# A change to a kernel

A Trainium2 kernel in Tile for eight cores. Each change is traced through the code before it is run; then its result is given, and at the end why.

## The inputs

From the reference program:

~~~python
D_MODEL = 2048
BATCH = 1
SEQ = 256
DEPTH = 1
CONV_DIM = D_MODEL
CONV_WIDTH = 3
GDN_K_HEADS = 16
GDN_V_HEADS = 32
GDN_K_DIM = D_MODEL // GDN_K_HEADS
GDN_V_DIM = D_MODEL // GDN_V_HEADS
GDN_QK_WIDTH = GDN_K_HEADS * GDN_K_DIM
GDN_V_WIDTH = GDN_V_HEADS * GDN_V_DIM
GDN_CONV_WIDTH = 4
GDN_CHUNK = 64
FOX_HEADS = 16
FOX_DIM = D_MODEL // FOX_HEADS
FOX_WIDTH = FOX_HEADS * FOX_DIM
Q_BLOCK = 128
D_FF = 4 * D_MODEL
LN_EPS = 1e-5
NORM_EPS = 1e-6
DEEPNORM_ALPHA = (2 * DEPTH) ** 0.25
DEEPNORM_BETA = (8 * DEPTH) ** -0.25
SPLIT_SIZES = (CONV_DIM, CONV_DIM, CONV_DIM,
               GDN_QK_WIDTH, GDN_QK_WIDTH, GDN_V_WIDTH, GDN_V_WIDTH,
               GDN_V_HEADS, GDN_V_HEADS,
               FOX_WIDTH, FOX_WIDTH, FOX_WIDTH, FOX_HEADS,
               D_MODEL, D_MODEL, D_MODEL)
IN_WIDTH = sum(SPLIT_SIZES)
kernel_name = 'hybrid_conv_gdn_fox_gated_merge_deepnorm_adaln'
~~~

The reference program's inputs, by name, type and shape, before any split over the cores:

~~~text
x: bfloat16 [1, 256, 2048]
c: bfloat16 [1, 2048]
w_ada: bfloat16 [1, 2048, 12288]
b_ada: bfloat16 [1, 12288]
w_in: bfloat16 [1, 2048, 26704]
conv_w: bfloat16 [1, 3, 2048]
gdn_conv_w: bfloat16 [1, 4, 6144]
gdn_a_log: bfloat16 [1, 32]
gdn_dt_bias: bfloat16 [1, 32]
gdn_norm_w: bfloat16 [1, 64]
fox_f_bias: bfloat16 [1, 16]
w_branch_a: bfloat16 [1, 2048, 2048]
w_branch_b: bfloat16 [1, 2048, 2048]
w_branch_c: bfloat16 [1, 2048, 2048]
w_o: bfloat16 [1, 2048, 2048]
ln1_g: bfloat16 [1, 2048]
ln1_b: bfloat16 [1, 2048]
w_ff1: bfloat16 [1, 2048, 8192]
w_ff2: bfloat16 [1, 8192, 2048]
ln2_g: bfloat16 [1, 2048]
ln2_b: bfloat16 [1, 2048]
~~~

## The kernel

This version passes the check below. Parts that the changes do not touch are left out, as marked.

~~~python
import numpy as np
import ml_dtypes
from concourse import mybir, bass
BF = mybir.dt.bfloat16
FP = mybir.dt.float32
ACT = mybir.ActivationFunctionType
ALU = mybir.AluOpType
AX = mybir.AxisListType
G8 = [list(range(8))]
ALPHA = 2.0 ** 0.25
LEVELS = [2, 4, 8, 16, 32, 64]
SEC = dict(cb=0, cc=2048, ch=4096, gq=6144, gk=8192, gv=10240, gz=12288, gate=14336,
           fq=14400, fk=16448, fv=18496, ff=20544, ma=20560, mb=22608, mc=24656)
def input_shard_spec():
    s = ("core_a", "core_b", "hbm")
    return {
        "w_branch_a": (None, None, s), "w_branch_b": (None, None, s), "w_branch_c": (None, None, s),
        "w_o": (None, None, s), "w_ff1": (None, None, s), "w_ff2": (None, s, None), "x": (None, None, s),
        "conv_w": (None, None, s), "gdn_a_log": (None, s), "gdn_dt_bias": (None, s),
        "fox_f_bias": (None, s), "ln1_g": (None, s), "ln1_b": (None, s),
    }
def _consts():
    i = np.arange(128)
    r, c = i[:, None], i[None, :]
    low1 = ((r // 2 == c // 2) & (r % 2 == 1) & (c % 2 == 0)).astype(np.float32)
    b = [np.eye(128), -low1, -low1.T]
    for n in LEVELS:
        m = ((r // (2 * n) == c // (2 * n)) & ((r // n) % 2 == 1) & ((c // n) % 2 == 0)).astype(np.float32)
        b.append(-m.T)
    b.append((r == c // 16) * 1.0)
    b += [np.zeros((128, 128)), r <= c, np.ones((128, 128))]
    for t in range(2):
        b.append((r // 2 == c // 16) & (r % 2 == t) & (r < 16))
    cb = np.stack(b, 1).astype(ml_dtypes.bfloat16)
    f = [r <= c, np.where(c >= r, 1e30, 0.0), np.where(c < r, -1e30, 0.0), np.where(c > r, -1e30, 0.0),
         (r % 16 == c % 16) / 2048.0, (r == c // 16) * 1.0]
    cf = np.stack(f, 1).astype(np.float32)
    return cb, cf
def kernel(tc, ins, outs):
    nc = tc.nc
    V, S, P, T = nc.vector, nc.scalar, nc.gpsimd, nc.tensor
    cbn, cfn = _consts()
    cb_d = nc.inline_tensor(cbn, name="cb_d")
    cf_d = nc.inline_tensor(cfn, name="cf_d")
    with tc.sbuf_pool(name="w", bufs=10) as wp, tc.sbuf_pool(name="k", bufs=1) as kp, tc.sbuf_pool(name="b", bufs=4) as bp, \
            tc.sbuf_pool(name="t", bufs=2) as tp, tc.psum_pool(name="mm", bufs=4) as mp, \
            tc.psum_pool(name="ms", bufs=3) as sp:
        crow = kp.tile([16, 128], BF, name="crow")
        nc.sync.dma_start(out=crow[:], in_=ins["c"][0, :].rearrange("(k p) -> k p", p=128))
        cft = kp.tile([128, 6, 128], FP, name="cft")
        TRI = cft[:, 0, :]
# ... lines 52 to 54 left out
        pidp = nc.gpsimd.partition_id()
        gate = [None]
        def behind(ins):
            if gate[0] is not None:
                tc.add_manual_dep(ins.ins, gate[0].ins.name,
                                  mybir.DependencyInfo(mybir.DependencyClass.Sync, mybir.DependencyReason.DATA), reason="exchange first")
            return ins
        def wslot(src, name):
            t = wp.tile([128, 16, 256], BF, name=name, tag="w")
            behind(nc.sync.dma_start(out=t[:], in_=src.rearrange("(kt p) c -> p kt c", p=128)))
            return t
        def mm_tile(name):
            return mp.tile([128, 512], FP, name=name, tag="mm")
        def big(name):
            return bp.tile([128, 4160], BF, name=name, tag="big")[:]
        def ms_tile(shape, dt, name):
            return sp.tile(shape, dt, name=name, tag="ms")
        def bc(ap, ax, shape):
            return ap.unsqueeze(ax).broadcast_to(shape)
        nstream = [0]
        def gather(dst, src, pat):
            nstream[0] += 1
            with tc.collective(replica_groups=G8, shared_outs=[dst], sems=1, stream=f"x{nstream[0]}") as cc:
                inc = cc.remote_dma_broadcast_einops(dst, src, remote_sem=cc.sems[0], repeat=pat)
                cc.wait_inc(cc.sems[0], inc, acquire=[dst])
        def alltoall(dst, src, pat):
            nstream[0] += 1
            with tc.collective(replica_groups=G8, shared_outs=[dst], sems=1, stream=f"x{nstream[0]}") as cc:
                inc = cc.remote_dma_broadcast_einops(dst, src, remote_sem=cc.sems[0], rearrange=pat)
                cc.wait_inc(cc.sems[0], inc, acquire=[dst])
        S.preload_act_table_set("natural_log_exp_and_others")
        w_ada = ins["w_ada"]
        def ada_src(s):
            return w_ada[0, :, bass.ds(pid * 256 + s * 2048, 256)]
        ada_t = [wp.tile([128, 16, 256], BF, name=f"ada{s}", tag="w") for s in range(2)]
        for hf in range(2):
# ... lines 91 to 93 left out
        w_in = ins["w_in"]
        def sec_slot(nm):
            return wslot(w_in[0, :, bass.ds(pid * 256 + SEC[nm], 256)], "w_" + nm)
        gk_src = w_in[0, :, bass.ds(pid * 256 + SEC["gk"], 256)].rearrange("(R t p) c -> t p R c", t=2, p=128)
        gk_slot = wp.tile([128, 2, 8, 256], BF, name="w_gk", tag="w")
        for t in range(2):
            nc.sync.dma_start(out=gk_slot[:, t], in_=gk_src[t])
        xsb = kp.tile([128, 2, 256], BF, name="xsb")
        S.dma_start(out=xsb[:], in_=ins["x"][0, :, :].rearrange("(n p) c -> p n c", p=128))
        vec = kp.tile([23, 256], BF, name="vec")
        gcst = kp.tile([128, 10], BF, name="gcst")
        normw = kp.tile([128, 64], BF, name="normw")
# ... lines 106 to 112 left out
        S.dma_start(out=gcst[:, 4:6], in_=ins["fox_f_bias"][0, :].partition_broadcast(128))
        S.dma_start(out=gcst[:, 6:10], in_=ins["gdn_a_log"][0, :].partition_broadcast(128))
        ones_b = kp.tile([128, 128], BF, name="ones_b")
        V.memset(ones_b[:], 1.0)
        onesf = kp.tile([128, 128], FP, name="onesf")
        V.memset(onesf[:], 1.0)
        ONESF = onesf[:]
        c128_b = kp.tile([128, 128], BF, name="c128_b")
        V.memset(c128_b[:], 128.0)
        kb = kp.tile([128, 4], FP, name="kb")
        for i, val in enumerate((1.0, 1e-6, 128e-6, 1e-5)):
            V.memset(kb[:, i:i + 1], val)
        ONE, E6, E6Q, E5 = (kb[:, i:i + 1] for i in range(4))
        idt = kp.tile([128, 128], BF, name="idt")
        P.affine_select(out=idt[:], in_=ones_b[:], compare_op=ALU.is_equal, fill=0.0, base=0, pattern=[[-1, 128]], channel_multiplier=1)
        ident = idt[:]
        wj = sp.tile([128, 512], FP, name="wj", tag="fx", bufs=1)
        def warm(n, src):
            for _ in range(n):
                T.matmul(wj[:, 0:src.free_size()], lhsT=ones_b[:], rhs=src, start=True, stop=True)
        def sigmoid(dst, src, p=128):
            S.activation(dst, src, ACT.Exp, scale=-1.0)
            S.activation(dst, dst, ACT.Ln, bias=ONE[0:p])
            S.activation(dst, dst, ACT.Exp, scale=-1.0)
        def rsqrt(dst, src, eps, scale=1.0):
            S.activation(dst, src, ACT.Ln, bias=eps, scale=scale)
            S.activation(dst, dst, ACT.Exp, scale=-0.5)
        cth = kp.tile([16, 128], FP, name="cth")
        sigmoid(cth[:], crow[:], 16)
        cact = kp.tile([16, 128], BF, name="cact")
        V.tensor_tensor(cact[:], cth[:], crow[:], op=ALU.mult)
        ps = ms_tile([128, 16], BF, "ct_ps")
        T.transpose(ps[:], cact[:], ident[0:16, 0:16])
        cT = kp.tile([128, 16], BF, name="cT")
# ... lines 147 to 151 left out
        xT = kp.tile([128, 2, 256], BF, name="xT")
        V.tensor_copy(xT[:], xps[:])
        vT = kp.tile([128, 2, 23], FP, name="vT")
        bT = kp.tile([128, 2, 6], FP, name="bT")
        for t in range(2):
            ps = ms_tile([128, 6], BF, "bt_ps")
            T.transpose(ps[:], vec[0:6, t * 128:(t + 1) * 128], ident[0:6, 0:6])
            V.tensor_copy(bT[:, t, :], ps[:])
        def col(t, i):
            return vT[:, t, i:i + 1]
        def ada_cols(slot, s, t, dst, add_one=False, split=False):
            ps = mm_tile("ada_ps")
            for kt in range(16):
                T.matmul(ps[:, 0:1], lhsT=slot[:, kt, t * 128:(t + 1) * 128], rhs=cT[:, kt:kt + 1],
                         start=kt == 0, stop=kt == 15)
            if add_one:
                V.tensor_scalar(dst, ps[:, 0:1], bT[:, t, s:s + 1], 1.0, op0=ALU.add, op1=ALU.add)
            else:
                V.tensor_scalar(dst, ps[:, 0:1], bT[:, t, s:s + 1], None, op0=ALU.add)
        mloc = kp.tile([128, 2, 2], FP, name="mloc")
# ... lines 172 to 181 left out
        uloc = kp.tile([128, 2, 256], BF, name="uloc")
# ... lines 183 to 190 left out
        with tc.collective(replica_groups=G8, shared_outs=[uT], sems=2, stream="x0") as cc:
            incs = [cc.remote_dma_broadcast_einops(uT[:, t], uloc[:, t, :], remote_sem=cc.sems[t], repeat="R p c -> S p R c") for t in range(2)]
            for t in range(2):
                cc.wait_inc(cc.sems[t], incs[t], acquire=[uT[:, t]])
        xloc = kp.tile([128, 2, 256], FP, name="xloc")
        V.tensor_scalar(xloc[:], xT[:], ALPHA, None, op0=ALU.mult)
        yga, ygc, ygb = (big(nm)[:, 0:4096].rearrange("p (R t c) -> p R t c", R=8, t=2) for nm in ("yga", "ygc", "ygb"))
        KTS = [2 * R for R in range(8)] + [2 * R + 1 for R in range(8)]
        def uk(kt):
            return uT[:, kt % 2, kt // 2, :]
        gate[0] = ul1
        CB16 = 7 + len(LEVELS)
        cbt = kp.tile([128, 9 + len(LEVELS), 128], BF, name="cbt")
        for t in range(2):
            ps = ms_tile([128, 23], BF, "vt_ps")
            T.transpose(ps[:], vec[:, t * 128:(t + 1) * 128], ident[0:23, 0:23])
            V.tensor_copy(vT[:, t, :], ps[:])
        def chan_mm(slot, t, rhs, name, n=256):
            ps = mm_tile(name)
            for kt in KTS:
                T.matmul(ps[:, 0:n], lhsT=slot[:, kt, t * 128:(t + 1) * 128], rhs=rhs(kt), start=kt == KTS[0], stop=kt == KTS[-1])
            return ps
        urhs = uk
        def gk_mm():
            pss = [mm_tile("gk") for _ in range(2)]
            for half in range(2):
                for t in range(2):
                    for R in range(8):
                        T.matmul(pss[t][:, 0:256], lhsT=gk_slot[:, half, R, t * 128:(t + 1) * 128], rhs=uT[:, half, R, :],
                                 start=half == 0 and R == 0, stop=half == 1 and R == 7)
            return pss
        def conv_silu(nm, row0, dst):
            pss = gk_mm() if nm == "gk" else None
            slot = None if nm == "gk" else sec_slot(nm)
            for t in range(2):
                ps = pss[t] if pss else chan_mm(slot, t, urhs, nm)
                acc = tp.tile([128, 256], FP, name="cacc", tag="cacc")
                S.activation(acc[:], ps[:, 0:256], ACT.Copy, scale=col(t, row0 + 3))
                for sft in (1, 2, 3):
                    V.scalar_tensor_tensor(acc[:, sft:256], ps[:, 0:256 - sft], col(t, row0 + 3 - sft), acc[:, sft:256],
                                           op0=ALU.mult, op1=ALU.add)
                th = tp.tile([128, 256], FP, name="cth2", tag="cth2")
                sigmoid(th[:], acc[:])
                V.tensor_tensor(dst[:, t, :], th[:], acc[:], op=ALU.mult)
        k2 = kp.tile([128, 2, 256], BF, name="k2")
        q2 = kp.tile([128, 2, 256], BF, name="q2")
        v2 = kp.tile([128, 2, 256], BF, name="v2")
        conv_silu("gk", 13, k2)
        conv_silu("gq", 9, q2)
        conv_silu("gv", 17, v2)
        wg = kp.tile([128, 16, 80], BF, name="wg")
        behind(nc.sync.dma_start(out=wg[:, :, 0:64], in_=w_in[0, :, 14336:14400].rearrange("(kt p) c -> p kt c", p=128)))
        behind(nc.sync.dma_start(out=wg[:, :, 64:80], in_=w_in[0, :, 20544:20560].rearrange("(kt p) c -> p kt c", p=128)))
        slot = sec_slot("gz")
        behind(nc.sync.dma_start(out=cft[:], in_=cf_d[:, :, :]))
        behind(nc.sync.dma_start(out=cbt[:], in_=cb_d[:, :, :]))
        behind(S.dma_start(out=normw[:], in_=ins["gdn_norm_w"][0, :].partition_broadcast(128)))
        gs = kp.tile([128, 2, 10], FP, name="gs")
        for n in range(2):
            ps = mm_tile("gate_ps")
            for kt in KTS:
                T.matmul(ps[:, 0:80], lhsT=uk(kt)[:, n * 128:(n + 1) * 128], rhs=wg[:, kt, :], start=kt == KTS[0], stop=kt == KTS[-1])
            V.tensor_copy(gs[:, n, 0:4], ps[:, bass.ds(pidv * 4, 4)])
            V.tensor_copy(gs[:, n, 4:8], ps[:, bass.ds(pidv * 4 + 32, 4)])
            V.tensor_copy(gs[:, n, 8:10], ps[:, bass.ds(pidv * 2 + 64, 2)])
        zs = kp.tile([128, 2, 4, 64], FP, name="zs")
        for n in range(2):
# ... lines 258 to 260 left out
            th = tp.tile([128, 256], FP, name="zth", tag="cth2")
            sigmoid(th[:], ps[:, 0:256])
            zz = tp.tile([128, 256], FP, name="zz", tag="cacc")
# ... lines 264 to 266 left out
        beta = kp.tile([128, 2, 4], FP, name="beta")
        sigmoid(beta[:], gs[:, :, 0:4])
        sx = kp.tile([128, 2, 6], FP, name="sx")
        V.tensor_tensor(sx[:], gs[:, :, 4:10], bc(gcst[:, 0:6], 1, [128, 2, 6]), op=ALU.add)
        V.tensor_scalar(sx[:, :, 4:6], sx[:, :, 4:6], -1.0, None, op0=ALU.mult)
        ab = kp.tile([128, 2, 6], FP, name="ab")
        S.activation(ab[:], sx[:], ACT.Abs)
        ey = kp.tile([128, 2, 6], FP, name="ey")
        S.activation(ey[:], ab[:], ACT.Exp, scale=-1.0)
        wv = kp.tile([128, 2, 6], FP, name="wv")
        V.tensor_scalar(wv[:], ey[:], 1.0, None, op0=ALU.add)
        dv = kp.tile([128, 2, 6], FP, name="dv")
        V.tensor_scalar(dv[:], wv[:], -1.0, None, op0=ALU.add)
        e0 = kp.tile([128, 2, 6], FP, name="e0")
# ... lines 281 to 284 left out
        lw = kp.tile([128, 2, 6], FP, name="lw")
# ... lines 286 to 288 left out
        spl = kp.tile([128, 2, 6], FP, name="spl")
        V.scalar_tensor_tensor(spl[:], sx[:], 0.0, lw[:], op0=ALU.max, op1=ALU.add)
        ea = kp.tile([128, 4], FP, name="ea")
        S.activation(ea[:], gcst[:, 6:10], ACT.Exp)
        V.scalar_tensor_tensor(spl[:, :, 0:4], spl[:, :, 0:4], -1.0, bc(ea[:], 1, [128, 2, 4]), op0=ALU.mult, op1=ALU.mult)
        ghl = kp.tile([128, 2, 2, 6], BF, name="ghl")
        V.tensor_copy(ghl[:, 0], spl[:])
        V.tensor_tensor(ghl[:, 1], spl[:], ghl[:, 0], op=ALU.subtract)
        g = kp.tile([128, 2, 4], FP, name="g")
        V.tensor_copy(g[:], spl[:, :, 0:4])
        ZB, TB = 4 + len(LEVELS), 5 + len(LEVELS)
        ps = ms_tile([128, 2, 8], FP, "gc_ps")
        T.matmul(ps[:, 0, :], lhsT=TRI, rhs=g[:], start=True, stop=True)
        T.matmul(ps[:, 1, :], lhsT=ONESF, rhs=g[:], start=True, stop=True)
        gcum = kp.tile([128, 2, 4], FP, name="gcum")
        V.tensor_copy(gcum[:], ps[:, 0, :].rearrange("p (n h) -> p n h", n=2))
        ngcum = kp.tile([128, 2, 4], FP, name="ngcum")
        V.tensor_scalar(ngcum[:], gcum[:], -1.0, None, op0=ALU.mult)
        ksd = kp.tile([128, 4], FP, name="ksd")
        V.tensor_tensor(ksd[:], ps[:, 1, 0:4], gcum[:, 0, :], op=ALU.subtract)
        S.activation(ksd[:], ksd[:], ACT.Exp)
        bge = kp.tile([128, 4], FP, name="bge")
        S.activation(bge[:], gcum[:, 1, :], ACT.Exp)
        V.tensor_tensor(bge[:], bge[:], beta[:, 1, :], op=ALU.mult)
        D = kp.tile([128, 2, 4, 128], BF, name="D")
        DT = kp.tile([128, 2, 4, 128], BF, name="DT")
        egb = kp.tile([128, 4, 128], BF, name="egb")
        for n in range(2):
# ... lines 317 to 321 left out
            t1 = tp.tile([128, 4, 128], FP, name="t1", tag="t1", bufs=3)
            V.tensor_tensor(t1[:], ps[:], bc(cft[:, 1, :], 1, [128, 4, 128]), op=ALU.add)
            t2 = tp.tile([128, 4, 128], FP, name="t2", tag="t1", bufs=3)
# ... lines 325 to 330 left out
        kn = kp.tile([128, 2, 256], BF, name="kn")
        qn = kp.tile([128, 2, 256], BF, name="qn")
        for src, dst, lw_, eps in ((k2, kn, ones_b, E6), (q2, qn, c128_b, E6Q)):
            sq = tp.tile([128, 2, 256], BF, name="sq", tag="sq")
# ... lines 335 to 337 left out
            rs = tp.tile([128, 2, 256], FP, name="rs", tag="t1", bufs=3)
            rsqrt(rs[:], ps[:], eps)
            V.tensor_tensor(dst[:], src[:], rs[:], op=ALU.mult)
        ktok = kp.tile([128, 2, 2, 128], BF, name="ktok")
        ps = ms_tile([128, 2, 2, 128], BF, "kt_ps")
# ... lines 343 to 346 left out
        ps = ms_tile([128, 2, 4, 64], BF, "vt2_ps")
# ... lines 348 to 350 left out
        Rv = kp.tile([128, 2, 4, 64], BF, name="Rv")
        V.tensor_tensor(Rv[:], ps[:], bc(beta[:], 3, [128, 2, 4, 64]), op=ALU.mult)
        Rw = kp.tile([128, 4, 128], BF, name="Rw")
        KS = kp.tile([128, 4, 128], BF, name="KS")
# ... lines 355 to 357 left out
        qdT = kp.tile([128, 2, 2, 128], BF, name="qdT")
        V.tensor_tensor(qdT[:], bc(qn[:, :, 128:256], 2, [128, 2, 2, 128]), egb[:].rearrange("p (j i) c -> p j i c", j=2), op=ALU.mult)
        INT = kp.tile([128, 2, 4, 128], BF, name="INT")
        Ys = []
        NL = {}
        X, Y = {}, {}
        for n in range(2):
# ... lines 365 to 370 left out
            L = kp.tile([128, 4, 128], BF, name=f"L{n}")
# ... lines 372 to 379 left out
            LT = kp.tile([128, 4, 128], BF, name=f"LT{n}")
            S.copy(LT[:], pt[:])
            X[n] = kp.tile([128, 4, 128], BF, name=f"X{n}")
            Y[n] = kp.tile([128, 4, 128], BF, name=f"Y{n}")
            V.tensor_tensor(X[n][:], L[:], bc(cbt[:, 1, :], 1, [128, 4, 128]), op=ALU.mult)
            V.tensor_tensor(X[n][:], X[n][:], bc(ident, 1, [128, 4, 128]), op=ALU.add)
            V.tensor_tensor(Y[n][:], LT[:], bc(cbt[:, 2, :], 1, [128, 4, 128]), op=ALU.mult)
            V.tensor_tensor(Y[n][:], Y[n][:], bc(ident, 1, [128, 4, 128]), op=ALU.add)
            for li in range(len(LEVELS)):
                NL[n, li] = kp.tile([128, 4, 128], BF, name=f"NL{n}_{li % 3}", tag=f"NL{n}_{li % 3}")
                P.tensor_tensor(NL[n, li][:], LT[:], bc(cbt[:, 3 + li, :], 1, [128, 4, 128]), op=ALU.mult)
        for li, b in enumerate(LEVELS):
            last = li == len(LEVELS) - 1
            def half(ap, e):
                return ap.rearrange("p h (k e b) -> p h k e b", e=2, b=b)[:, :, :, e, :]
            def packed(ps):
                return ps[:].rearrange("p h (k b) -> p h k b", b=b)
            for n in range(2):
                A = tp.tile([128, 4, 128], BF, name=f"A{n}", tag=f"A{n}")
                P.memset(A[:], 0.0)
                pa = ms_tile([128, 4, 64], FP, "a_ps")
                for h in range(4):
                    T.matmul(packed(pa)[:, h], lhsT=NL[n, li][:, h, :], rhs=half(X[n][:], 0)[:, h], start=True, stop=True)
                S.copy(half(A[:], 0), packed(pa))
                if not last:
# ... lines 405 to 412 left out
        o = kp.tile([128, 2, 4, 64], FP, name="o")
        ps = ms_tile([128, 4, 64], FP, "u0_ps")
        for h in range(4):
            T.matmul(ps[:, h, :], lhsT=Y[0][:, h, :], rhs=Rv[:, 0, h, :], start=True, stop=True)
        u0 = kp.tile([128, 4, 64], BF, name="u0")
        V.tensor_copy(u0[:], ps[:])
        ps = ms_tile([128, 4, 64], FP, "u1_ps")
        for h in range(4):
            T.matmul(ps[:, h, :], lhsT=Y[1][:, h, :], rhs=Rv[:, 1, h, :], start=True, stop=True)
        u1 = kp.tile([128, 4, 64], FP, name="u1")
        S.copy(u1[:], ps[:])
        ps = ms_tile([128, 4, 128], FP, "wT_ps")
        for h in range(4):
            T.matmul(ps[:, h, :], lhsT=Rw[:, h, :], rhs=Y[1][:, h, :], start=True, stop=True)
        wT = kp.tile([128, 4, 128], BF, name="wT", tag="kn")
        S.copy(wT[:], ps[:])
        ps = ms_tile([128, 4, 64], FP, "s1_ps")
        for h in range(4):
            T.matmul(ps[:, h, :], lhsT=KS[:, h, :], rhs=u0[:, h, :], start=True, stop=True)
        s1 = kp.tile([128, 4, 64], BF, name="s1")
        V.tensor_copy(s1[:], ps[:])
        ps = ms_tile([128, 4, 64], FP, "o0_ps")
# ... lines 435 to 437 left out
        ps = ms_tile([128, 4, 64], FP, "ws_ps")
        for h in range(4):
            T.matmul(ps[:, h, :], lhsT=wT[:, h, :], rhs=s1[:, h, :], start=True, stop=True)
        vn = kp.tile([128, 4, 64], BF, name="vn")
        V.tensor_tensor(vn[:], u1[:], ps[:], op=ALU.subtract)
        ps = ms_tile([128, 4, 64], FP, "oq_ps")
# ... lines 444 to 446 left out
        ps = ms_tile([128, 4, 64], FP, "oi_ps")
# ... lines 448 to 450 left out
        osq = kp.tile([128, 2, 4, 64], FP, name="osq")
        S.activation(osq[:], o[:], ACT.Square)
        oss = kp.tile([128, 8], FP, name="oss")
        V.tensor_reduce(oss[:], osq[:].rearrange("p n h v -> p (n h) v"), axis=AX.X, op=ALU.add)
        rsqrt(oss[:], oss[:], E6, 1.0 / 64)
        V.tensor_tensor(o[:], o[:], zs[:], op=ALU.mult)
        yb = kp.tile([128, 8, 64], BF, name="yb", tag="ktok")
        V.tensor_tensor(yb[:], o[:].rearrange("p n h v -> p (n h) v"), bc(oss[:], 2, [128, 8, 64]), op=ALU.mult)
        ps = ms_tile([128, 2, 256], BF, "yb_ps")
        for n in range(2):
            for t in range(2):
                T.transpose(ps[:, t, n * 128:(n + 1) * 128], yb[:, n * 4 + t * 2:n * 4 + t * 2 + 2, :].rearrange("p a b -> p (a b)"), ident)
        ybT = kp.tile([128, 2, 256], BF, name="ybT", tag="qn")
        V.tensor_copy(ybT[:], ps[:])
        gather(ygb[:], ybT[:], "R p t c -> S p R t c")
        fq = kp.tile([128, 2, 256], BF, name="fq", tag="k2")
        fk = kp.tile([128, 2, 256], BF, name="fk", tag="q2")
        fv = kp.tile([128, 2, 256], BF, name="fv", tag="v2")
        slot = sec_slot("fq")
        for t in range(2):
            ps = chan_mm(slot, t, urhs, "fq_ps")
            S.activation(fq[:, t, :], ps[:, 0:256], ACT.Copy, scale=128.0 ** -0.5)
        slot = sec_slot("fk")
        for t in range(2):
            ps = chan_mm(slot, t, urhs, "fk_ps")
            S.copy(fk[:, t, :], ps[:, 0:256])
        slot = sec_slot("fv")
        for n in range(2):
            ps = mm_tile("fv_ps")
            for kt in KTS:
                T.matmul(ps[:, 0:256], lhsT=uk(kt)[:, n * 128:(n + 1) * 128], rhs=slot[:, kt, :], start=kt == KTS[0], stop=kt == KTS[-1])
            S.copy(fv[:, n, :], ps[:, 0:256])
        MF = kp.tile([128, 2, 384], FP, name="MF")
        for j in range(2):
            ps = sp.tile([128, 256], FP, name="fb_ps", tag="fx", bufs=1)
            for n in range(2):
                for x in range(2):
                    T.matmul(ps[:], lhsT=ghl[:, x, n, 4 + j:5 + j].broadcast_to([128, 128]),
                             rhs=cbt[:, TB - n:TB + 2 - n, :].rearrange("p a b -> p (a b)"), start=n == 0 and x == 0, stop=n == 1 and x == 1)
            V.tensor_tensor(MF[:, j, 0:128], ps[:, 0:128], cft[:, 3, :], op=ALU.add)
            S.copy(MF[:, j, 128:256], ps[:, 0:128])
            V.tensor_tensor(MF[:, j, 256:384], ps[:, 128:256], cft[:, 3, :], op=ALU.add)
        ycT = kp.tile([128, 2, 256], BF, name="ycT")
        for j in range(2):
            ps = sp.tile([128, 384], FP, name="s_ps", tag="fx", bufs=1)
            T.matmul(ps[:, 0:128], lhsT=fq[:, j, 0:128], rhs=fk[:, j, 0:128], start=True, stop=True)
            T.matmul(ps[:, 128:384], lhsT=fq[:, j, 128:256], rhs=fk[:, j, :], start=True, stop=True)
            s_ = tp.tile([128, 512], FP, name="s_", tag="t1", bufs=3)[:, 0:384]
            V.tensor_tensor(s_[:], ps[:], MF[:, j, :], op=ALU.add)
            mx = tp.tile([128, 2], FP, name="mx", tag="mx")
# ... lines 501 to 503 left out
            pe = tp.tile([128, 384], BF, name="pe", tag="pe")
            sm = tp.tile([128, 2], FP, name="sm", tag="sm")
# ... lines 506 to 508 left out
            V.tensor_scalar(pe[:, 0:128], pe[:, 0:128], sm[:, 0:1], None, op0=ALU.mult)
            V.tensor_scalar(pe[:, 128:384], pe[:, 128:384], sm[:, 1:2], None, op0=ALU.mult)
            pt = sp.tile([128, 384], BF, name="pt_ps", tag="fx", bufs=1)
            for i in range(3):
                T.transpose(pt[:, i * 128:(i + 1) * 128], pe[:, i * 128:(i + 1) * 128], ident)
            pT = tp.tile([128, 512], BF, name="pT", tag="pT")
# ... lines 515 to 517 left out
            ps = sp.tile([128, 256], FP, name="fo_ps", tag="fx", bufs=1)
            T.matmul(ps[:], lhsT=fv[:, 0, j * 128:(j + 1) * 128], rhs=pT[:, 0:256], start=True, stop=False)
            T.matmul(ps[:], lhsT=fv[:, 1, j * 128:(j + 1) * 128], rhs=pT[:, 256:512], start=False, stop=True)
            S.copy(ycT[:, j, :], ps[:])
        gather(ygc[:], ycT[:], "R p t c -> S p R t c")
        cbs = kp.tile([128, 2, 256], FP, name="cbs")
        slot = sec_slot("cb")
        for t in range(2):
            ps = chan_mm(slot, t, urhs, "cb_ps")
            S.copy(cbs[:, t, :], ps[:, 0:256])
        ccs = kp.tile([128, 2, 256], FP, name="ccs")
        slot = sec_slot("cc")
        for t in range(2):
            ps = chan_mm(slot, t, urhs, "cc_ps")
            S.copy(ccs[:, t, :], ps[:, 0:256])
        yaT = kp.tile([128, 2, 256], BF, name="yaT")
        slot = sec_slot("ch")
        for t in range(2):
            ps = chan_mm(slot, t, urhs, "ch_ps")
            V.tensor_tensor(ccs[:, t, :], ccs[:, t, :], ps[:, 0:256], op=ALU.mult)
            acc = tp.tile([128, 256], FP, name="cacc3", tag="cacc")
            V.tensor_scalar(acc[:], ccs[:, t, :], col(t, 8), None, op0=ALU.mult)
            for sft in (1, 2):
                V.scalar_tensor_tensor(acc[:, sft:256], ccs[:, t, 0:256 - sft], col(t, 8 - sft), acc[:, sft:256],
                                       op0=ALU.mult, op1=ALU.add)
            V.tensor_tensor(yaT[:, t, :], acc[:], cbs[:, t, :], op=ALU.mult)
        gather(yga[:], yaT[:], "R p t c -> S p R t c")
        mg = {}
        for nm in ("ma", "mc", "mb"):
            mg[nm] = kp.tile([128, 2, 256], BF, name="g_" + nm, tag={"ma": "egb", "mc": "L0", "mb": "L1"}[nm])
            slot = sec_slot(nm)
            for t in range(2):
                ps = chan_mm(slot, t, urhs, nm + "_ps")
                sgt = tp.tile([128, 256], FP, name="sgt", tag="cth2")
                S.activation(sgt[:], ps[:, 0:256], ACT.Exp, scale=-1.0)
                S.activation(sgt[:], sgt[:], ACT.Ln, bias=ONE)
                S.activation(mg[nm][:, t, :], sgt[:], ACT.Exp, scale=-1.0)
        macc = kp.tile([128, 2, 256], FP, name="macc", tag="cbs")
        mT = kp.tile([128, 2, 2, 128], BF, name="mT", tag="Rw")
        for bi, (nm, wn, yg) in enumerate((("ma", "w_branch_a", yga), ("mc", "w_branch_c", ygc))):
            slot = wslot(ins[wn][0, :, :], wn)
            for t in range(2):
# ... lines 560 to 562 left out
                else:
                    tm = tp.tile([128, 256], FP, name="tm", tag="cacc")
                    V.tensor_tensor(tm[:], mg[nm][:, t, :], ps[:, 0:256], op=ALU.mult)
                    V.tensor_tensor(macc[:, t, :], macc[:, t, :], tm[:], op=ALU.add)
        with tc.manual_schedule(engines={mybir.EngineType.PE}):
            slot = wslot(ins["w_branch_b"][0, :, :], "w_branch_b")
            mgt = big("mgt")[:, 0:4096].rearrange("p (h R t c) -> p h R t c", h=2, R=8, t=2)
            for hf in range(2):
                hs = slice(hf * 128, hf * 128 + 128)
                for t in range(2):
                    ps = chan_mm(slot, t, lambda kt: ygb[:, kt // 2, kt % 2, hs], "w_branch_b_ps", n=128)
                    tm = tp.tile([128, 128], FP, name="tm", tag="tm")
                    V.tensor_tensor(tm[:], mg["mb"][:, t, hs], ps[:, 0:128], op=ALU.mult)
                    mlast = V.tensor_tensor(mT[:, hf, t, :], macc[:, t, hs], tm[:], op=ALU.add)
                gather(mgt[:, hf], mT[:, hf], "R p t c -> S p R t c")
            madd = kp.tile([128, 2, 4], FP, name="madd")
            for i, s in enumerate((2, 3, 4)):
                slot = wslot(ada_src(s), f"ada{s}")
                for t in range(2):
                    ada_cols(slot, s, t, madd[:, t, i:i + 1], s == 4)
            Gp = kp.tile([128, 2], FP, name="Gp")
            Bp = kp.tile([128, 2], FP, name="Bp")
            V.tensor_tensor(Gp[:], vT[:, :, 21], madd[:, :, 2], op=ALU.mult)
            V.tensor_tensor(Bp[:], vT[:, :, 22], madd[:, :, 2], op=ALU.mult)
            V.tensor_tensor(Bp[:], Bp[:], madd[:, :, 1], op=ALU.add)
            z = kp.tile([128, 2, 256], FP, name="z", tag="D")
            zz = kp.tile([128, 2, 2, 256], BF, name="zzs", tag="zs")
            zG = kp.tile([128, 2, 2, 130], BF, name="zG")
            for hf in range(2):
                V.tensor_copy(zG[:, hf, :, 128], Gp[:])
                V.tensor_copy(zG[:, hf, :, 129], Bp[:])
            slot = wslot(ins["w_o"][0, :, :], "w_o")
            zGg = big("zGg").rearrange("p (h R t c) -> p h R t c", h=2, R=8, t=2)
            for hf in range(2):
                hs = slice(hf * 128, hf * 128 + 128)
                for t in range(2):
                    ps = chan_mm(slot, t, lambda kt: mgt[:, hf, kt // 2, kt % 2, :], "wo_ps", n=128)
                    V.scalar_tensor_tensor(z[:, t, hs], ps[:, 0:128], madd[:, t, 0:1], xloc[:, t, hs], op0=ALU.mult, op1=ALU.add)
                    V.tensor_scalar(zG[:, hf, t, 0:128], z[:, t, hs], Gp[:, t:t + 1], None, op0=ALU.mult)
                gather(zGg[:, hf], zG[:, hf], "R p t c -> S p R t c")
            ada5 = wslot(ada_src(5), "ada5")
            xr = kp.tile([128, 2, 256], BF, name="xr", tag="qdT")
            g2b = kp.tile([128, 256], FP, name="g2b", tag="Y1")
            lnb = kp.tile([128, 2, 256], FP, name="lnb", tag="o")
            def late_setup():
                ps = ms_tile([16, 128], BF, "g2t_ps")
                T.transpose(ps[:], g2g[:].rearrange("p R t -> p (R t)"), ident)
                g2r = kp.tile([16, 128], BF, name="g2r")
                V.tensor_copy(g2r[:], ps[:])
                ps = ms_tile([128, 2, 128], FP, "g2b_ps")
                for t in range(2):
                    T.matmul(ps[:, t, :], lhsT=cbt[0:16, CB16 + t, :], rhs=g2r[:], start=True, stop=True)
                S.copy(g2b[:], ps[:].rearrange("p t c -> p (t c)"))
                lnr = kp.tile([8, 2, 256], BF, name="lnr")
                nc.sync.dma_start(out=lnr[:, 0, :], in_=ins["ln2_g"][0, :].rearrange("(b c) -> b c", b=8))
# ... lines 618 to 621 left out
                x1 = kp.tile([128, 2, 256], FP, name="x1", tag="DT")
                x1b = kp.tile([128, 2, 256], BF, name="x1b", tag="KS")
                ga1 = kp.tile([128, 2, 2], FP, name="ga1")
                V.tensor_scalar(ga1[:], vT[:, :, 21:23], ALPHA, None, op0=ALU.mult)
                for t in range(2):
                    V.tensor_tensor(x1[:, t, :], z[:, t, :], mu1[:], op=ALU.subtract)
                    V.tensor_tensor(x1[:, t, :], x1[:, t, :], rs1[:], op=ALU.mult)
                    V.tensor_scalar(x1b[:, t, :], x1[:, t, :], ga1[:, t, 0:1], ga1[:, t, 1:2], op0=ALU.mult, op1=ALU.add)
                xrt = kp.tile([128, 2, 256], BF, name="xrt", tag="LT0")
# ... lines 631 to 633 left out
                        T.transpose(ps[:, t * 128:(t + 1) * 128], x1b[:, t, n * 128:(n + 1) * 128], ident)
                    V.tensor_copy(xrt[:, n, :], ps[:])
                    alltoall(xr[:, n, :], xrt[:, n, :], "R (S a) c -> S (R a) c")
            hl = kp.tile([128, 8, 256], BF, name="hl")
            w1, w2 = [], []
            for j in range(4):
                gate[0] = ul1 if j < 2 else mlast
                w1.append(wslot(ins["w_ff1"][0, :, j * 256:(j + 1) * 256], f"ff1_{j}"))
            def ff1_post(ft, ps):
                cc_ = tp.tile([128, 2], FP, name="cc_", tag="cc_")
                V.tensor_scalar(cc_[:, 0:1], ps[:, 128:129], -1.0, None, op0=ALU.mult)
                V.tensor_copy(cc_[:, 1:2], ps[:, 129:130])
                acc = ps[:, 0:260].rearrange("p (h c) -> p h c", h=2)[:, :, 0:128]
                u1_ = tp.tile([128, 2, 128], FP, name="u1_", tag="cacc")
                V.scalar_tensor_tensor(u1_[:], mu1[:].rearrange("p (h c) -> p h c", h=2), cc_[:, 0:1], acc, op0=ALU.mult, op1=ALU.add)
                V.tensor_tensor(u1_[:], u1_[:], rs1[:].rearrange("p (h c) -> p h c", h=2), op=ALU.mult)
                r_ = tp.tile([128, 256], FP, name="r_", tag="cth2")
                S.activation(r_[:], u1_[:].rearrange("p h c -> p (h c)"), ACT.Relu, bias=cc_[:, 1:2])
                S.activation(hl[:, ft, :], r_[:], ACT.Square)
            for t in range(2):
                S.copy(zz[:, t, 0, :], z[:, t, :])
                S.activation(zz[:, t, 1, :], z[:, t, :], ACT.Square)
            pss = [mm_tile("ff1_ps") for _ in range(2)]
            for hf in range(2):
                if hf == 1:
# ... lines 659 to 661 left out
                    st1 = kp.tile([1, 2, 512], BF, name="st1", tag="osq")
                    V.tensor_copy(st1[:, 0], ps[0:1, :])
                    stlast = V.tensor_tensor(st1[:, 1], ps[0:1, :], st1[:, 0], op=ALU.subtract)
                    sg1 = kp.tile([8, 2, 512], BF, name="sg1", tag="ccs")
                    gather(sg1[:], st1[:], "R p x f -> S (R p) x f")
                for t in range(2):
                    for kt in range(16):
                        T.matmul(pss[t][:, hf * 130:hf * 130 + 130], lhsT=w1[0][:, kt, t * 128:(t + 1) * 128],
                                 rhs=zGg[:, hf, kt // 2, kt % 2, :], start=kt == 0, stop=kt == 15)
            gate[0] = stlast
            for j in range(4):
                slot = wp.tile([128, 2, 2048], BF, name=f"ff2_{j}", tag="w")
                behind(nc.sync.dma_start(out=slot[:], in_=ins["w_ff2"][0, j * 256:(j + 1) * 256, :].rearrange("(t p) c -> p t c", p=128)))
                w2.append(slot)
            ps = ms_tile([128, 512], FP, "l1_bps")
            for x in range(2):
                T.matmul(ps[:], lhsT=ones_b[0:8, :], rhs=sg1[:, x], start=x == 0, stop=x == 1)
            mu1 = kp.tile([128, 256], FP, name="mu1", tag="X0")
            rs1 = kp.tile([128, 256], FP, name="rs1", tag="X1")
            va1 = kp.tile([128, 256], FP, name="va1", tag="Y0")
            V.tensor_scalar(mu1[:], ps[:, 0:256], 1.0 / 2048, None, op0=ALU.mult)
            V.tensor_tensor(rs1[:], mu1[:], mu1[:], op=ALU.mult)
            V.scalar_tensor_tensor(va1[:], ps[:, 256:512], 1.0 / 2048, rs1[:], op0=ALU.mult, op1=ALU.subtract)
            V.tensor_scalar(va1[:], va1[:], 0.0, None, op0=ALU.max)
            rsqrt(rs1[:], va1[:], E5)
            for t in range(2):
                ff1_post(t, pss[t])
            for t in range(2):
                ada_cols(ada5, 5, t, madd[:, t, 3:4])
            g2c = kp.tile([128, 2], BF, name="g2c")
            V.tensor_copy(g2c[:], madd[:, :, 3])
            g2g = kp.tile([128, 8, 2], BF, name="g2g")
            gather(g2g[:], g2c[:], "R p t -> S p R t")
            for ft in range(2, 8):
                ps = mm_tile("ff1_ps")
                for kt in range(16):
                    T.matmul(ps[:, 0:260], lhsT=w1[ft // 2][:, kt, (ft % 2) * 128:(ft % 2) * 128 + 128],
                             rhs=zGg[:, :, kt // 2, kt % 2, :], start=kt == 0, stop=kt == 15)
                ff1_post(ft, ps)
                if ft == 5:
                    late_setup()
            pzt = wp.tile([128, 2, 8, 256], BF, name="pzt", tag="w")
            rect = wp.tile([128, 2, 8, 256], BF, name="rect", tag="w")
            ogt = wp.tile([128, 2, 8, 256], BF, name="ogt", tag="w")
            def ff2_mm(n, q):
                ps = mm_tile("ff2_ps")
                for ft in range(8):
                    T.matmul(ps[:], lhsT=hl[:, ft, n * 128:(n + 1) * 128], rhs=w2[ft // 2][:, ft % 2, q * 512:(q + 1) * 512],
                             start=ft == 0, stop=ft == 7)
                S.copy(pzt[:, n, 2 * q, :], ps[:, 0:256])
                V.tensor_copy(pzt[:, n, 2 * q + 1, :], ps[:, 256:512])
            def finish(n):
                ps = ms_tile([128, 256], FP, "sum_ps")
                for R in range(8):
                    T.matmul(ps[:], lhsT=ident, rhs=rect[:, n, R, :], start=R == 0, stop=R == 7)
                z2 = tp.tile([128, 256], FP, name="z2", tag="cacc")
                st = tp.tile([128, 2], FP, name="st", tag="st")
                V.tensor_tensor(z2[:], ps[:], g2b[:], op=ALU.mult)
                V.scalar_tensor_tensor(z2[:], z2[:], 1.0, xr[:, n, :], op0=ALU.mult, op1=ALU.add, accum_out=st[:, 0:1])
                sq_ = tp.tile([128, 256], FP, name="sq_", tag="cth2")
                S.activation(sq_[:], z2[:], ACT.Square, accum_out=st[:, 1:2])
                return z2, st
            def finish2(n, z2, st):
                ps = ms_tile([128, 2], FP, "st_ps")
                T.matmul(ps[:], lhsT=cft[:, 4, :], rhs=st[:], start=True, stop=True)
                mv = tp.tile([128, 2], FP, name="mv", tag="mv")
                V.tensor_copy(mv[:], ps[:])
                vr = tp.tile([128, 2], FP, name="vr", tag="vr")
                V.scalar_tensor_tensor(vr[:, 0:1], mv[:, 0:1], mv[:, 0:1], mv[:, 1:2], op0=ALU.mult, op1=ALU.subtract)
                V.tensor_scalar(vr[:, 0:1], vr[:, 0:1], -1.0, 0.0, op0=ALU.mult, op1=ALU.max)
                rsqrt(vr[:, 1:2], vr[:, 0:1], E5)
                V.tensor_scalar(z2[:], z2[:], mv[:, 0:1], vr[:, 1:2], op0=ALU.subtract, op1=ALU.mult)
                V.tensor_tensor(z2[:], z2[:], lnb[:, 0, :], op=ALU.mult)
                yt = tp.tile([128, 256], BF, name="yt", tag="yt")
                V.tensor_tensor(yt[:], z2[:], lnb[:, 1, :], op=ALU.add)
                return yt
            def store(n, yt):
                with tc.collective(replica_groups=G8, shared_outs=[ogt[:, n]], sems=1, stream=f"st{n}") as cc:
                    inc = cc.remote_dma_broadcast_einops(ogt[:, n], yt[:], remote_sem=cc.sems[0], repeat="R (b a) c -> S (R a) b c", sizes={"b": 8})
                    cc.wait_inc(cc.sems[0], inc, acquire=[ogt[:, n]])
                nc.sync.dma_start(out=outs[0][0, n * 128:(n + 1) * 128, :], in_=ogt[:, n].rearrange("p b c -> p (b c)"))
            if True:
# ... lines 744 to 756 left out
~~~

## The check

Each version is built for the chip and then run in the instruction-level simulator with its race detector on. The run must end, and the outputs must be finite and agree with the reference within bounds. A version can fail by a data race, a semaphore race, a deadlock, NaN or inf, wrong values, a read of memory that it has not written, or a refusal by the build. The simulator fills memory that was never written with NaN and refuses most reads of bytes that still belong to an earlier tile. Tile gives a tile its slot at its first write; tiles of one tag take their slots in the order in which the code first writes them, while other ready work may be reordered; a deadlock over slots is found when the kernel is built.

## Change 1, to the kernel above

~~~diff
--- before.py
+++ after.py
@@ -42,7 +42,7 @@
     cbn, cfn = _consts()
     cb_d = nc.inline_tensor(cbn, name="cb_d")
     cf_d = nc.inline_tensor(cfn, name="cf_d")
-    with tc.sbuf_pool(name="w", bufs=10) as wp, tc.sbuf_pool(name="k", bufs=1) as kp, tc.sbuf_pool(name="b", bufs=4) as bp, \
+    with tc.sbuf_pool(name="w", bufs=12) as wp, tc.sbuf_pool(name="k", bufs=1) as kp, tc.sbuf_pool(name="b", bufs=4) as bp, \
             tc.sbuf_pool(name="t", bufs=2) as tp, tc.psum_pool(name="mm", bufs=4) as mp, \
             tc.psum_pool(name="ms", bufs=3) as sp:
         crow = kp.tile([16, 128], BF, name="crow")
@@ -462,7 +462,28 @@
                 T.transpose(ps[:, t, n * 128:(n + 1) * 128], yb[:, n * 4 + t * 2:n * 4 + t * 2 + 2, :].rearrange("p a b -> p (a b)"), ident)
         ybT = kp.tile([128, 2, 256], BF, name="ybT", tag="qn")
         V.tensor_copy(ybT[:], ps[:])
-        gather(ygb[:], ybT[:], "R p t c -> S p R t c")
+        cbs = kp.tile([128, 2, 256], FP, name="cbs")
+        slot = sec_slot("cb")
+        for t in range(2):
+            ps = chan_mm(slot, t, urhs, "cb_ps")
+            S.copy(cbs[:, t, :], ps[:, 0:256])
+        ccs = kp.tile([128, 2, 256], FP, name="ccs")
+        slot = sec_slot("cc")
+        for t in range(2):
+            ps = chan_mm(slot, t, urhs, "cc_ps")
+            S.copy(ccs[:, t, :], ps[:, 0:256])
+        yaT = kp.tile([128, 2, 256], BF, name="yaT")
+        slot = sec_slot("ch")
+        for t in range(2):
+            ps = chan_mm(slot, t, urhs, "ch_ps")
+            V.tensor_tensor(ccs[:, t, :], ccs[:, t, :], ps[:, 0:256], op=ALU.mult)
+            acc = tp.tile([128, 256], FP, name="cacc3", tag="cacc")
+            V.tensor_scalar(acc[:], ccs[:, t, :], col(t, 8), None, op0=ALU.mult)
+            for sft in (1, 2):
+                V.scalar_tensor_tensor(acc[:, sft:256], ccs[:, t, 0:256 - sft], col(t, 8 - sft), acc[:, sft:256],
+                                       op0=ALU.mult, op1=ALU.add)
+            V.tensor_tensor(yaT[:, t, :], acc[:], cbs[:, t, :], op=ALU.mult)
+        gather(yga[:], yaT[:], "R p t c -> S p R t c")
         fq = kp.tile([128, 2, 256], BF, name="fq", tag="k2")
         fk = kp.tile([128, 2, 256], BF, name="fk", tag="q2")
         fv = kp.tile([128, 2, 256], BF, name="fv", tag="v2")
@@ -520,28 +541,7 @@
             T.matmul(ps[:], lhsT=fv[:, 1, j * 128:(j + 1) * 128], rhs=pT[:, 256:512], start=False, stop=True)
             S.copy(ycT[:, j, :], ps[:])
         gather(ygc[:], ycT[:], "R p t c -> S p R t c")
-        cbs = kp.tile([128, 2, 256], FP, name="cbs")
-        slot = sec_slot("cb")
-        for t in range(2):
-            ps = chan_mm(slot, t, urhs, "cb_ps")
-            S.copy(cbs[:, t, :], ps[:, 0:256])
-        ccs = kp.tile([128, 2, 256], FP, name="ccs")
-        slot = sec_slot("cc")
-        for t in range(2):
-            ps = chan_mm(slot, t, urhs, "cc_ps")
-            S.copy(ccs[:, t, :], ps[:, 0:256])
-        yaT = kp.tile([128, 2, 256], BF, name="yaT")
-        slot = sec_slot("ch")
-        for t in range(2):
-            ps = chan_mm(slot, t, urhs, "ch_ps")
-            V.tensor_tensor(ccs[:, t, :], ccs[:, t, :], ps[:, 0:256], op=ALU.mult)
-            acc = tp.tile([128, 256], FP, name="cacc3", tag="cacc")
-            V.tensor_scalar(acc[:], ccs[:, t, :], col(t, 8), None, op0=ALU.mult)
-            for sft in (1, 2):
-                V.scalar_tensor_tensor(acc[:, sft:256], ccs[:, t, 0:256 - sft], col(t, 8 - sft), acc[:, sft:256],
-                                       op0=ALU.mult, op1=ALU.add)
-            V.tensor_tensor(yaT[:, t, :], acc[:], cbs[:, t, :], op=ALU.mult)
-        gather(yga[:], yaT[:], "R p t c -> S p R t c")
+        gather(ygb[:], ybT[:], "R p t c -> S p R t c")
         mg = {}
         for nm in ("ma", "mc", "mb"):
             mg[nm] = kp.tile([128, 2, 256], BF, name="g_" + nm, tag={"ma": "egb", "mc": "L0", "mb": "L1"}[nm])
@@ -576,7 +576,8 @@
                     mlast = V.tensor_tensor(mT[:, hf, t, :], macc[:, t, hs], tm[:], op=ALU.add)
                 gather(mgt[:, hf], mT[:, hf], "R p t c -> S p R t c")
             madd = kp.tile([128, 2, 4], FP, name="madd")
-            for i, s in enumerate((2, 3, 4)):
+            wo_slot = wslot(ins["w_o"][0, :, :], "w_o")
+            for i, s in enumerate((2, 3, 4, 5)):
                 slot = wslot(ada_src(s), f"ada{s}")
                 for t in range(2):
                     ada_cols(slot, s, t, madd[:, t, i:i + 1], s == 4)
@@ -591,16 +592,14 @@
             for hf in range(2):
                 V.tensor_copy(zG[:, hf, :, 128], Gp[:])
                 V.tensor_copy(zG[:, hf, :, 129], Bp[:])
-            slot = wslot(ins["w_o"][0, :, :], "w_o")
             zGg = big("zGg").rearrange("p (h R t c) -> p h R t c", h=2, R=8, t=2)
             for hf in range(2):
                 hs = slice(hf * 128, hf * 128 + 128)
                 for t in range(2):
-                    ps = chan_mm(slot, t, lambda kt: mgt[:, hf, kt // 2, kt % 2, :], "wo_ps", n=128)
+                    ps = chan_mm(wo_slot, t, lambda kt: mgt[:, hf, kt // 2, kt % 2, :], "wo_ps", n=128)
                     V.scalar_tensor_tensor(z[:, t, hs], ps[:, 0:128], madd[:, t, 0:1], xloc[:, t, hs], op0=ALU.mult, op1=ALU.add)
                     V.tensor_scalar(zG[:, hf, t, 0:128], z[:, t, hs], Gp[:, t:t + 1], None, op0=ALU.mult)
                 gather(zGg[:, hf], zG[:, hf], "R p t c -> S p R t c")
-            ada5 = wslot(ada_src(5), "ada5")
             xr = kp.tile([128, 2, 256], BF, name="xr", tag="qdT")
             g2b = kp.tile([128, 256], FP, name="g2b", tag="Y1")
             lnb = kp.tile([128, 2, 256], FP, name="lnb", tag="o")
@@ -634,10 +633,10 @@
                         T.transpose(ps[:, t * 128:(t + 1) * 128], x1b[:, t, n * 128:(n + 1) * 128], ident)
                     V.tensor_copy(xrt[:, n, :], ps[:])
                     alltoall(xr[:, n, :], xrt[:, n, :], "R (S a) c -> S (R a) c")
-            hl = kp.tile([128, 8, 256], BF, name="hl")
+            hl = big("hl")[:, 0:2048].rearrange("p (f c) -> p f c", f=8)
             w1, w2 = [], []
             for j in range(4):
-                gate[0] = ul1 if j < 2 else mlast
+                gate[0] = ul1
                 w1.append(wslot(ins["w_ff1"][0, :, j * 256:(j + 1) * 256], f"ff1_{j}"))
             def ff1_post(ft, ps):
                 cc_ = tp.tile([128, 2], FP, name="cc_", tag="cc_")
@@ -650,6 +649,10 @@
                 r_ = tp.tile([128, 256], FP, name="r_", tag="cth2")
                 S.activation(r_[:], u1_[:].rearrange("p h c -> p (h c)"), ACT.Relu, bias=cc_[:, 1:2])
                 S.activation(hl[:, ft, :], r_[:], ACT.Square)
+            g2c = kp.tile([128, 2], BF, name="g2c")
+            V.tensor_copy(g2c[:], madd[:, :, 3])
+            g2g = kp.tile([128, 8, 2], BF, name="g2g")
+            gather(g2g[:], g2c[:], "R p t -> S p R t")
             for t in range(2):
                 S.copy(zz[:, t, 0, :], z[:, t, :])
                 S.activation(zz[:, t, 1, :], z[:, t, :], ACT.Square)
@@ -668,8 +671,8 @@
                     for kt in range(16):
                         T.matmul(pss[t][:, hf * 130:hf * 130 + 130], lhsT=w1[0][:, kt, t * 128:(t + 1) * 128],
                                  rhs=zGg[:, hf, kt // 2, kt % 2, :], start=kt == 0, stop=kt == 15)
-            gate[0] = stlast
             for j in range(4):
+                gate[0] = mlast if j == 0 else stlast
                 slot = wp.tile([128, 2, 2048], BF, name=f"ff2_{j}", tag="w")
                 behind(nc.sync.dma_start(out=slot[:], in_=ins["w_ff2"][0, j * 256:(j + 1) * 256, :].rearrange("(t p) c -> p t c", p=128)))
                 w2.append(slot)
@@ -686,12 +689,6 @@
             rsqrt(rs1[:], va1[:], E5)
             for t in range(2):
                 ff1_post(t, pss[t])
-            for t in range(2):
-                ada_cols(ada5, 5, t, madd[:, t, 3:4])
-            g2c = kp.tile([128, 2], BF, name="g2c")
-            V.tensor_copy(g2c[:], madd[:, :, 3])
-            g2g = kp.tile([128, 8, 2], BF, name="g2g")
-            gather(g2g[:], g2c[:], "R p t -> S p R t")
             for ft in range(2, 8):
                 ps = mm_tile("ff1_ps")
                 for kt in range(16):
@@ -719,21 +716,23 @@
                 V.tensor_tensor(z2[:], ps[:], g2b[:], op=ALU.mult)
                 V.scalar_tensor_tensor(z2[:], z2[:], 1.0, xr[:, n, :], op0=ALU.mult, op1=ALU.add, accum_out=st[:, 0:1])
                 sq_ = tp.tile([128, 256], FP, name="sq_", tag="cth2")
-                S.activation(sq_[:], z2[:], ACT.Square, accum_out=st[:, 1:2])
-                return z2, st
-            def finish2(n, z2, st):
+                V.scalar_tensor_tensor(sq_[:], z2[:], 1.0, z2[:], op0=ALU.mult, op1=ALU.mult, accum_out=st[:, 1:2])
+                return z2, st, sq_
+            def finish2(n, z2, st, sq_):
                 ps = ms_tile([128, 2], FP, "st_ps")
                 T.matmul(ps[:], lhsT=cft[:, 4, :], rhs=st[:], start=True, stop=True)
+                zg = tp.tile([128, 256], FP, name="zg", tag="zg")
+                V.tensor_tensor(zg[:], z2[:], lnb[:, 0, :], op=ALU.mult)
                 mv = tp.tile([128, 2], FP, name="mv", tag="mv")
                 V.tensor_copy(mv[:], ps[:])
-                vr = tp.tile([128, 2], FP, name="vr", tag="vr")
+                vr = tp.tile([128, 3], FP, name="vr", tag="vr")
                 V.scalar_tensor_tensor(vr[:, 0:1], mv[:, 0:1], mv[:, 0:1], mv[:, 1:2], op0=ALU.mult, op1=ALU.subtract)
-                V.tensor_scalar(vr[:, 0:1], vr[:, 0:1], -1.0, 0.0, op0=ALU.mult, op1=ALU.max)
-                rsqrt(vr[:, 1:2], vr[:, 0:1], E5)
-                V.tensor_scalar(z2[:], z2[:], mv[:, 0:1], vr[:, 1:2], op0=ALU.subtract, op1=ALU.mult)
-                V.tensor_tensor(z2[:], z2[:], lnb[:, 0, :], op=ALU.mult)
+                V.tensor_scalar(vr[:, 0:1], vr[:, 0:1], 0.0, None, op0=ALU.min)
+                rsqrt(vr[:, 1:2], vr[:, 0:1], E5, -1.0)
+                V.scalar_tensor_tensor(vr[:, 2:3], mv[:, 0:1], -1.0, vr[:, 1:2], op0=ALU.mult, op1=ALU.mult)
+                V.scalar_tensor_tensor(sq_[:], lnb[:, 0, :], vr[:, 2:3], lnb[:, 1, :], op0=ALU.mult, op1=ALU.add)
                 yt = tp.tile([128, 256], BF, name="yt", tag="yt")
-                V.tensor_tensor(yt[:], z2[:], lnb[:, 1, :], op=ALU.add)
+                V.scalar_tensor_tensor(yt[:], zg[:], vr[:, 1:2], sq_[:], op0=ALU.mult, op1=ALU.add)
                 return yt
             def store(n, yt):
                 with tc.collective(replica_groups=G8, shared_outs=[ogt[:, n]], sems=1, stream=f"st{n}") as cc:
~~~

### Trace

1. The hunks in order.
 - `bufs=12` for pool `w`: two more slots of 16·256·2 = 8192 B.
 - The cb/cc/ch block and `gather(yga...)` move ahead of fq, with tiles `cbs`, `ccs`, `yaT`, tags `cacc`, `mm`, `w`, `big`.
 - `gather(ygb...)` moves behind `gather(ygc...)`.
 - `wo_slot` is loaded before the ada loop, which gains s = 5 and replaces `ada5`; the w_o matmul reads `wo_slot`.
 - `hl` moves from `kp` to tag `big`. All four ff1 loads are gated on `ul1`.
 - `g2c`, `g2g` and their gather move before the statistics. The late `ada_cols(ada5...)` goes.
 - ff2_0 is gated on `mlast`, ff2_1 to ff2_3 on `stlast`.
 - `finish`/`finish2`: Square moves to VectorE, new tile `zg`, `vr` is three wide, and the affine is refactored.

2. Space. The growth is 16384 B (w) plus 2·1024 B (`zg`) less 4096 B (`hl`), about 14 KiB. The fixed parts are w 12·8192 = 98304 B and big 4·8320 = 33280 B, together 131584 B. The printed `kp` tiles come to roughly 70.7 kB, including D, DT, INT, osq, o, xloc, zs, cbs and ccs at 2048 B each, six NL tags at 1024 B, cft 3072 B, cbt 3840 B and MF 3072 B. The printed `t` tags come to about 24 kB (t1 6144, A0 and A1 4096, the others smaller). That is near 226.3 kB. The physical size per partition is 224 KiB = 229376 B, while the Trainium skill's SBUF page gives about 208 KiB = 212992 B after the descriptor scratch. The same count for the earlier version gives about 212.0 kB. Lines 172 to 181, 183 to 190, 365 to 370, 372 to 379 and 405 to 412 are left out, so neither total closes. The earlier version lies about 1 kB under the smaller limit before any omitted tile is added, which makes it likely that the builder's limit is above 208 KiB, though nothing printed proves this. A refusal for space remains an open risk.

3. Slots of tag `big`. First writes follow `uT`, `yga`, `ygc`, `ygb`, `mgt`, `zGg`, `hl`. Four slots hold the first four. Does `mgt` wait on something behind it? `yga` is last read by the w_branch_a matmuls and `uT` by the ma/mc/mb section matmuls, both before the manual block. At `gather(mgt[:, 0]...)`, `ygb` is still needed for hf = 1, but `yga`, `ygc` and `uT` drain without `mgt`. `zGg` takes another of these. `hl` is first written in `ff1_post(0)`, after `mgt`'s last read by `wo_ps`. Then zGg and hl are live and two slots are spare, so no cycle forms.

4. Shape of `hl`: `big("hl")[:, 0:2048]` viewed as f = 8 by c = 256. `hl[:, ft, :]` for ft = 0, 2, 7 covers columns 0:256, 512:768 and 1792:2048. ff2 reads the same indices after all eight are written. No unwritten column beyond 2048 is read.

5. Slots of tag `w`, counting first writes: 1–2 ada0/1, 3 gk, 4–6 gq/gv/gz, 7–9 cb/cc/ch, 10–12 fq/fk/fv, 13–15 ma/mc/mb, 16 branch_a, 17 branch_c, 18 branch_b, 19 w_o, 20–23 ada2–5, 24–27 ff1, 28–31 ff2, 32–34 pzt/rect/ogt. Tile 13 needs one of the first twelve freed, which ada0 provides. Tile 24 needs twelve frees among 1–23, reached by section matmuls that need only earlier loads. Can an early load starve `branch_b`? It cannot, since its first write precedes w_o's in code order. At the end ff1 and ff2 hold 8 and the last three make 11 of 12. Even with ff2 all loaded while w_o is live, the ada tiles are released first in PE order.

6. Gates. `ff2_0` waits on `mlast`, a VectorE op that needs branch_b (tile 18), whose load precedes it in slot order. `ff2_1..3` wait on `stlast`, which needs z, hence w_o (19) and ada2–5 (20–23), all loaded earlier. No PE instruction before `stlast` reads an ff2 tile; the first reader is `ff2_mm`. `ul1` for ff1_2 and ff1_3 is an early instruction, so removing their `mlast` edge only permits an earlier prefetch, and slot release still orders the write.

7. The ada loop. i = 0, 1, 2, 3 pairs with s = 2, 3, 4, 5. `madd` has width 4 and `bT` width 6, so `madd[:, t, 3:4]` and `bT[:, t, 5:6]` are in range. `s == 4` adds one only for i = 2, as `Gp` expects. `V.tensor_copy(g2c[:], madd[:, :, 3])` follows both writes. `g2g` is gathered before `late_setup` reads it (partly left out: late_setup). Its gather now precedes `sg1`'s on all eight cores alike; each `gather` has its own stream.

8. The moved conv block. `cbs` is written before `yaT` reads it, and `ccs` by S.copy before the multiply. `uT`, `vT` (col 6 to 8) and the w_in sections are all ready at this point. Later owners of these slots are `macc` (tag cbs) and `sg1` (tag ccs), both still after the last reads. `ybT`, tag `qn`, now waits longer for its gather. Does a later tile claim `qn`? None printed does. `ygb` is gathered before the first w_branch_b matmul reads it, and the acquire in `cc.wait_inc` orders that.

9. `finish`. The VectorE product z2·1·z2 with `accum_out=st[:, 1:2]` has the form of the line above it, and both inputs are fp32 SBUF tiles starting at partition 0, so the VectorE quadrant hazard does not arise. `z2` is complete before it is squared, since Tile places the wait.

10. `finish2` algebra with mean m and E. `vr0` = m² − E, clamped by min 0, equals −max(E − m², 0). `rsqrt(..., E5, -1.0)` gives Ln(var + 1e-5), then exp(−½·), the same value; the Ln argument stays at least 1e-5. `vr2` = −m·rs. `sq_` = g·vr2 + b, and `yt` = (z2·g)·rs + sq_ = (z2 − m)·rs·g + b. Column 2 exists because `vr` became [128, 3]. `sq_` is overwritten after its accumulation; its tag `cth2` has two buffers for n = 0, 1, and its ff1 users are finished by then.

11. The calls to `finish` and `finish2` lie in lines 744 to 756, left out and unchanged. A starred pass of the tuple accepts three values and a two-name unpack would not; the lines do not show which.

12. Weighing. No race, wrong index, unwritten read or slot cycle was found. The riskiest new access is `hl` in a recycled `big` slot; it closes because `mgt`, `zGg` and `hl` are written in that order after `yga`, `ygc` and `uT` have their last reads. What remains is space and the hidden call form, both of which would be build refusals. The forecast is a pass, with refusal for space as the main alternative.

Verdict before the run: it passes the check (chance of passing: 73 in 100).

### Result

The version was refused by the build.

~~~text
ValueError: Not enough space for pool "t" with 23.875 kb per partition, max_allocated=0 in MemoryType.SB. There was 9.96875 kb per partition left
Pool allocated at kernel.py:53
~~~

## Trying a fix

Step 2 left space open; the message settles it. Pool "t" asks for 23.875 KiB, with 9.96875 KiB left: 13.90625 KiB, or 14240 B, short. The change adds two w slots of 16·256·2 = 8192 B and two zg buffers of 1024 B, and takes the 4096 B of hl out of kp: 14336 B net. The version before thus had only 96 B spare. The line that sets it off is `bufs=12`. A repair has to give back at least 14240 B. Removing zg's 2048 B is too little, and `bufs=11` returns only 8192 B. `bufs=10` returns 16384 B and leaves every reordering, early load, gate and the new finish arithmetic in place, without fresh sharing of kp tags.

~~~diff
--- before.py
+++ after.py
@@ -43,5 +43,5 @@
     cb_d = nc.inline_tensor(cbn, name="cb_d")
     cf_d = nc.inline_tensor(cfn, name="cf_d")
-    with tc.sbuf_pool(name="w", bufs=12) as wp, tc.sbuf_pool(name="k", bufs=1) as kp, tc.sbuf_pool(name="b", bufs=4) as bp, \
+    with tc.sbuf_pool(name="w", bufs=10) as wp, tc.sbuf_pool(name="k", bufs=1) as kp, tc.sbuf_pool(name="b", bufs=4) as bp, \
             tc.sbuf_pool(name="t", bufs=2) as tp, tc.psum_pool(name="mm", bufs=4) as mp, \
             tc.psum_pool(name="ms", bufs=3) as sp:
~~~

Pool t should fit with 16384 − 14240 = 2144 B to spare. With ten w slots, ff2_0 follows branch_b, w_o, ada2 to ada5 and four ff1 tiles, and takes branch_b's slot or a later freed one. The four ff1, four ff2, pzt and rect make ten; ogt follows the release of an ff1 tile, which needs no ogt. No slot cycle appears. The left-out calls of finish and finish2 remain the main risk of a hidden fault. Chance of passing: 82 in 100.

The patched version passed the check.

The pass confirms that ten `w` slots fit and that no slot cycle or second fault was hidden; the patched version was not run on a chip. It cures the shortage but gives up the two added slots of load-ahead, so "leaves every reordering, early load" goes too far: the order and gates stay, while loads may wait longer for a slot. The spare bytes were calculated, not shown.

## Why change 1 failed

The rule is that all SBUF pools that are open together must fit in the usable SBUF of a partition; the Trainium skill's SBUF page gives about 208 KiB once the descriptor scratch is taken off. The pools open in the order `w`, `k`, `b`, `t`, so `t` meets what the others leave, though `w` is the one that grew most. Before the change, `bufs=10` and a single-slot `hl` with no `zg` kept the sum just inside.

On a chip. The build refuses this version, so no program exists and nothing reaches a chip.

The trace in hindsight. Step 2 went wrong. It had nearly the right sums, about 226.3 kB against about 208 KiB, then set the limit aside: "makes it likely that the builder's limit is above 208 KiB". An old total about 1 kB under 208 KiB is just what a kernel packed to that limit shows, and it leaves no room for a 14 KiB growth.

The printed tiles alone point to the refusal: 98304 (w) + about 70656 (k) + 33280 (b) = about 202240 B, leaving some 10600 B of about 212800 for a pool near 24 kB. The omitted tiles could only make the total larger. Step 12 then ranked the refusal as a mere alternative.

Step 11's doubt over the call form is settled by the patched version, which keeps the three-value return and passes. The loads that step 6 names do come before `stlast`, for two reasons: z itself reads only `madd[:, t, 0:1]`, so ada2, and the other ada loads come before it because the manual PE order puts their matmuls ahead of the w_o matmuls.

To carry over. When a change raises `bufs` or adds tiles in any SBUF pool, add up the slots of all pools that are open together and compare the sum with about 208 KiB per partition. An earlier total just under that figure means the growth must be paid for, not that the limit is higher.
